# A change to a kernel

A Trainium2 kernel in raw Bass. Each change is traced through the code before it is run; then its result is given, and at the end why.

## The inputs

From the reference program:

~~~python
D_MODEL = 1024
BATCH = 1
SEQ = 1024
DEPTH = 1
DEC_BATCH = 1
DEC_SEQ = 32
PAST_LEN = 512
CHUNK = 64
N_META = 16
D_RG = 1024
N_RG_HEADS = 16
RG_HEAD_DIM = D_RG // N_RG_HEADS
RG_CONV = 4
RG_C = 8.0
D_CV = 1024
CV_CONV = 31
D_MIX = D_RG + D_CV
D_IN = 2 * D_RG + 3 * D_CV
EPS = 1e-6
kernel_name = 'hymba_rglru_conformer_stream_step'
_drawn_inputs = setup_inputs
def setup_inputs(seed: int = 0) -> dict:
    key = jax.random.key(seed)
    ks = jax.random.split(key, 24)
    f32 = jnp.float32
    nrm = lambda k, s, sc: jax.random.normal(k, s, f32) * sc
    u = jax.random.uniform(ks[12], (DEPTH, D_RG), f32, 0.9, 0.999)
    a0 = u ** (1.0 / RG_C)
    lam = jnp.log(a0) - jnp.log1p(-a0)
    return {
        'x_prompt': nrm(ks[0], (BATCH, SEQ, D_MODEL), 1.0),
        'x_sample': nrm(ks[1], (DEC_BATCH, DEC_SEQ, D_MODEL), 1.0),
        'state_rg_h': nrm(ks[2], (DEPTH, DEC_BATCH, D_RG), 0.5),
        'state_rg_conv': nrm(ks[3], (DEPTH, DEC_BATCH, RG_CONV - 1, D_RG), 1.0),
        'state_cv_conv': nrm(ks[4], (DEPTH, DEC_BATCH, CV_CONV - 1, D_CV), 0.5),
        'meta_tokens': nrm(ks[5], (N_META, D_MODEL), 1.0),
        'pre_norm_g': 1.0 + nrm(ks[6], (DEPTH, D_MODEL), 0.02),
        'w_in': nrm(ks[7], (DEPTH, D_MODEL, D_IN), D_MODEL ** -0.5),
        'rg_conv_w': nrm(ks[8], (DEPTH, RG_CONV, D_RG), RG_CONV ** -0.5),
        'rg_conv_b': nrm(ks[9], (DEPTH, D_RG), 0.02),
        'rg_wa': nrm(ks[10], (DEPTH, N_RG_HEADS, RG_HEAD_DIM, RG_HEAD_DIM), RG_HEAD_DIM ** -0.5),
        'rg_ba': nrm(ks[11], (DEPTH, D_RG), 0.02),
        'rg_wx': nrm(ks[13], (DEPTH, N_RG_HEADS, RG_HEAD_DIM, RG_HEAD_DIM), RG_HEAD_DIM ** -0.5),
        'rg_bx': nrm(ks[14], (DEPTH, D_RG), 0.02),
        'rg_lambda': lam,
        'cv_conv_w': nrm(ks[15], (DEPTH, CV_CONV, D_CV), CV_CONV ** -0.5),
        'cv_conv_b': nrm(ks[16], (DEPTH, D_CV), 0.02),
        'cv_ln_g': 1.0 + nrm(ks[17], (DEPTH, D_CV), 0.02),
        'cv_ln_b': nrm(ks[18], (DEPTH, D_CV), 0.02),
        'cv_w_pw2': nrm(ks[19], (DEPTH, D_CV, D_CV), D_CV ** -0.5),
        'cv_b_pw2': nrm(ks[20], (DEPTH, D_CV), 0.02),
        'w_out': nrm(ks[21], (DEPTH, D_MIX, D_MODEL), D_MIX ** -0.5),
        'post_norm_g': 1.0 + nrm(ks[22], (DEPTH, D_MODEL), 0.02),
    }
def setup_inputs(seed=0):
    import zlib
    import numpy as np
    out = dict(_drawn_inputs(seed))
    spreads = {}
    factors = {'rg_ba': 8.0,
     'rg_bx': 8.0,
     'cv_conv_b': 2.737,
     'cv_ln_g': 4.788,
     'cv_ln_b': 5.623,
     'cv_b_pw2': 3.459,
     'post_norm_g': 3.99}
    for name, (base, spread) in spreads.items():
        noise = np.random.default_rng([zlib.crc32(name.encode()), seed]).standard_normal(out[name].shape)
        drawn = base * np.exp(spread * noise) if base else spread * noise
        out[name] = __import__('jax').numpy.asarray(drawn.astype(out[name].dtype))
    for name, factor in factors.items():
        out[name] = (out[name] * factor).astype(out[name].dtype)
    return out
~~~

## The kernel

This version passes the check below. Parts that the changes do not touch are left out, as marked.

~~~python
from contextlib import ExitStack
import numpy as np
import concourse.bass as bass
from concourse import mybir
from concourse.alu_op_type import AluOpType as ALU
F32 = mybir.dt.float32
F32R = mybir.dt.float32r
ACT = mybir.ActivationFunctionType
P = 128
D = 1024
KT = D // P
META, SEQ, DEC = 16, 1024, 32
T = META + SEQ + DEC
TO = SEQ + DEC
# ... lines 15 to 17 left out
assert sum(n for _, n in XCH) == T and 3 * OCH == TO
RW = 4
RPAD = RW - 1
R_SAMPLE_IN = RPAD + META + SEQ + RPAD
R_LEN = 1080
R_CH = R_LEN // 3
R_SAMPLE = R_SAMPLE_IN - RPAD
R_IN = R_LEN + RPAD
assert R_SAMPLE + DEC <= R_LEN
CW = 31
CPAD = CW - 1
V_SAMPLE_IN = CPAD + META + SEQ + CPAD
V_IN = V_SAMPLE_IN + DEC
C_LEN = SEQ + CPAD + DEC
C_SAMPLE = SEQ + CPAD
C_CH = C_LEN // 3
assert 3 * C_CH == C_LEN and META + C_LEN + CPAD == V_IN
P_CW, P_RW, P_RB, P_BA, P_BX, P_LAM, P_CB, P_LG, P_LB, P_B2, P_PG, P_H0, P_RS, P_CS = (
    0, 31, 35, 36, 37, 38, 39, 40, 41, 42, 43, 44, 45, 48)
PAR = P_CS + CPAD
# ... lines 38 to 40 left out
NOUT = O_CS + CPAD
# ... lines 42 to 45 left out
BANK = {"g": [2, 3, 4], "v": [0, 1, 2], "gr": [3, 4, 0], "x": [1, 2, 3], "gc": [4, 0, 1]}
GATE_BANK = [(4, 0), (0, 1), (1, 2)]
ACC_BANK = 5
FIRST_BANK = {"g": [4, 5, 6], "v": [1, 2, 3]}
X_BANK = [0, 2, 4, 0, 2, 0, 2, 0, 2]
GAIN_BANK = 6
# ... lines 52 to 54 left out
MEAN_BANK, VAR_BANK = 5, 2
# ... lines 56 to 65 left out
N_IN = NS * KT
N_PW = N_IN
N_OUT = N_IN + KT
LATE_PW, LATE_OUT = 0, KT
SQ_SLOT = [0, 1, 2, 3, 1, 4, 3, 2]
# ... lines 71 to 77 stand in the diff
def build(nc, x_prompt, x_sample, state_rg_h, state_rg_conv, state_cv_conv, meta_tokens, pre_norm_g,
          w_in, rg_conv_w, rg_conv_b, rg_wa, rg_ba, rg_wx, rg_bx, rg_lambda, cv_conv_w, cv_conv_b,
          cv_ln_g, cv_ln_b, cv_w_pw2, cv_b_pw2, w_out, post_norm_g,
          y_prompt, y_sample, rg_h_p, rg_c_p, cv_c_p, rg_h_s, rg_c_s, cv_c_s):
# ... lines 82 to 108 left out
    WHI = [w_hi[:, 0], w_hi[:, 1], w2_hi[:, :, :]]
    WLO = [w_lo[:, 0], w_lo[:, 1], w2_lo[:, :, :]]
# ... lines 111 to 127 left out
    rb = put("rb", [R_LEN])
# ... lines 129 to 132 left out
    rg_x = put("rg_x", [R_LEN])
    rg_xh = put("rg_xh", [R_LEN], F32R)
    y_rg = put("y_rg", [TO])
    silu_gc = put("silu_gc", [TO])
# ... lines 137 to 146 left out
    tanh_g = put("tanh_g", [T])
    cv_in = put("cv_in", [2, V_IN])
# ... lines 149 to 156 left out
    silu_l = at("silu_l", [2, TO], F32, cv_bufs)
    state_rows = at("state_rows", [D], F32, rstd_at)
    assert arena + 4 * KT * TO <= cv_bufs
    yr = at("yr", [KT, TO], F32, arena)
# ... lines 161 to 179 left out
    ps = nc.alloc_psum_tensor("ps", [P, 8, 512], F32)
    acc = ps[:, ACC_BANK:8, :].rearrange("p b n -> p (b n)")[:, 0:C_LEN]
    silu_spill = nc.dram_tensor("silu_spill", [KT, P, TO], F32, kind="Internal").ap()
    yr_spill = nc.dram_tensor("yr_spill", [KT, P, TO], F32, kind="Internal").ap()
    ctx = ExitStack()
    with ctx:
        def sem(name):
            return ctx.enter_context(nc.semaphore(name))
# ... lines 188 to 205 left out
        pads = sem("pads")
        w_loaded = [sem("w_loaded0"), sem("w_loaded1")]
        sp_steps = sem("sp_steps")
        w_his = sem("w_his")
        w_los = sem("w_los")
        late_los = sem("late_los")
        proj = sem("proj")
        g_read = sem("g_read")
        v_copied = sem("v_copied")
        one_added = sem("one_added")
        glu_done = sem("glu_done")
        x_read = sem("x_read")
        gc_read = sem("gc_read")
        gr_read = sem("gr_read")
# ... lines 220 to 229 left out
        rtaps = sem("rtaps")
        rgxh = sem("rgxh")
# ... lines 232 to 242 left out
        y_done = sem("y_done")
# ... lines 244 to 256 left out
        csum_ahead = sem("csum_ahead")
        ln_rstd = sem("ln_rstd")
        z_done = sem("z_done")
# ... lines 260 to 265 stand in the diff
        silu_loaded = [sem("silu_loaded0"), sem("silu_loaded1")]
        pw = sem("pw")
        yc = sem("yc")
# ... lines 269 to 291 left out
        first = P - META
        x_tiles = [[(0, meta_tokens, 0, META), (META, xp_v, 0, first)]]
        for t in range(1, 8):
            x_tiles.append([(0, xp_v, first + (t - 1) * P, P)])
        x_tiles.append([(0, xp_v, SEQ - META, META), (META, xs_v, 0, DEC)])
        x_rows = [P] * 8 + [META + DEC]
        NX = len(x_tiles)
        x_dmas = [len(t) for t in x_tiles]
        assert first + 7 * P == SEQ - META
        def x_landed(t):
            return 16 * sum(x_dmas[u] for u in range(t % 4, t + 1, 4))
        out_tiles = [[(640, P), (768, P), (896, P), (SEQ, DEC)], [(256, P), (384, P), (512, P)],
# ... lines 304 to 311 left out
        def _(sp):
# ... lines 313 to 317 left out
            def load_w(slot, src):
                sp.dma_start(wstage[:, slot], src).then_inc(w_loaded[slot], 16)
# ... lines 320 to 347 left out
            def spill_y(c):
                sp.wait_ge(y_done, 2 * c + 2)
                after_reg_wait()
                sp.dma_start(yr_spill[bass.ds(c, 1)], y_rg[:, :]).then_inc(yr_out, 16)
# ... lines 352 to 391 left out
            with sp.Fori(0, 2) as p:
                for h in range(2):
                    sp.wait_ge(yc, p * 2 + h + 1)
# ... lines 395 to 404 left out
            for h in range(2):
                sp.wait_ge(yc, 4 + h + 1)
# ... lines 407 to 415 left out
            for j, tiles in enumerate(out_tiles):
                for i, (c0, rows) in enumerate(tiles):
                    n = tile_base[j] + i
                    src, r0 = (xp_v, c0) if c0 < SEQ else (xs_v, 0)
                    if X_AFTER[n] == 1:
                        sp.wait_ge(last_half, 1)
                    elif X_AFTER[n] == 2:
# ... lines 423 to 425 left out
            for j, tiles in enumerate(out_tiles):
                for i, (c0, rows) in enumerate(tiles):
                    n = tile_base[j] + i
                    dst, r0 = (y_prompt[0], c0) if c0 < SEQ else (y_sample[0], 0)
# ... lines 430 to 439 left out
        def _(pool):
# ... lines 441 to 447 left out
            TT = pool.tensor_tensor
            def take_wait():
                pool.sem_inc(pool_steps, 1)
            def w_lo_part(slot, stage, n):
                pool.wait_ge(w_his, n)
                TT(WLO[slot], wstage[:, stage], WHI[slot], ALU.subtract).then_inc(w_los, 1)
            def add_one(d):
                pool.wait_ge(g_read, 2 * d + 2)
                take_wait()
# ... lines 457 to 463 stand in the diff
            def rg_low(c):
                pool.wait_ge(rgxh, c + 1)
                if not (isinstance(c, int) and c == 0):
                    pool.wait_ge(h_done, 2 * c)
                TT(rg_xl[:, :], rg_x[:, :], rg_xh[:, :], ALU.subtract).then_inc(rgxl, 1)
            def y_part(c, gr_reads=None):
                pool.wait_ge(h_done, 2 * c + 2)
                pool.wait_ge(gr_read, gr_reads or 2 * c + 2)
                TT(y_rg[:, 0:SEQ], rb[:, META:META + SEQ], y_rg[:, 0:SEQ], ALU.mult).then_inc(y_done, 1)
                TT(y_rg[:, SEQ:TO], rb[:, R_SAMPLE:R_SAMPLE + DEC], y_rg[:, SEQ:TO], ALU.mult)\
                    .then_inc(y_done, 1)
            def sum_channels(k):
# ... lines 476 to 479 left out
                TT(total, total, conv_out[:, bass.ds(k, 1), :], ALU.add).then_inc(csummed, 1)
            def lo_of(i, c0, k, slot):
                w_lo_part(slot, w_stage(c0, k), w_number(i, c0, k))
            def tile(i, c0, fst=False, last=False):
                c, b = i * 2 + c0, c0 % 2
                if fst:
                    w_lo_part(1, 1, 4)
# ... lines 487 to 489 left out
                add_one(c + 1)
                lo_of(i, c0, W_X, WSLOT["x"])
                conv_input(c + 1, 1 - b)
                lo_of(i, c0, W_GC, WSLOT["gc"])
                if not fst:
                    y_part(c - 1)
                    if isinstance(c, int) and c == 2:
                        pool.wait_ge(conv_done, 2)
                        TT(csum[:, :], conv_out[:, 0, :], conv_out[:, 1, :], ALU.add).then_inc(csummed, 1)
                    elif not (isinstance(c, int) and c == 1):
# ... lines 500 to 505 left out
            pool.wait_ge(w_loaded[0], 16)
            pool.tensor_copy(WHI[0], wstage[:, 0]).then_inc(w_his, 1)
            w_lo_part(0, 0, 1)
# ... lines 509 to 513 left out
            for m, w in enumerate((rg_wa, rg_wx)):
                for b in range(2):
                    pool.dma_start(gate_w[64 * b:64 * b + 64, (m + b) % 2],
                                   w[0].rearrange("(c b) i j -> b i c j", b=2)[b]).then_inc(gatew_loaded, 16)
            w_lo_part(1, 1, 2)
            pool.wait_ge(par_turned, 1)
            pool.memset(rg_in[:, 0:RPAD], 0.0).then_inc(pads, 1)
# ... lines 521 to 529 stand in the diff
            with pool.Fori(1, 2) as i:
                tile(i, 1)
                tile(i, 2)
            tile(0, 5)
            tile(0, 6, last=True)
            w_lo_part(WSLOT["x"], 1, N_IN - 2)
            w_lo_part(WSLOT["gc"], 0, N_IN - 1)
            sum_channels(KT - 2)
            w_lo_part(WSLOT["gr"], 1, N_IN)
            for n, (a, b, squares) in enumerate(SQ_POOL):
# ... lines 540 to 546 stand in the diff
            for dst, row, n in ((rg_h_p[0], O_HP, 1), (rg_h_s[0], O_HS, 1), (rg_c_p[0, 0], O_RP, RPAD),
                                (rg_c_s[0, 0], O_RS, RPAD), (cv_c_p[0, 0], O_CP, CPAD),
                                (cv_c_s[0, 0], O_CS, CPAD)):
                pool.dma_start(dst, state_rows[row:row + n, :]).then_inc(st_out, 16)
            pool.wait_ge(st_out, 16 * 6)
        @block.tensor
        def _(pe):
# ... lines 554 to 557 left out
            def chunk(s, j, bank=None, between={}):
                bank = BANK[s][j] if bank is None else bank
                c0, n = (META + j * OCH, OCH) if s in ("gr", "gc") else XCH[j]
                w = WSLOT[s]
                for k in range(KT):
                    mm = product(ps[:, bank, 0:n], WHI[w][:, k], WLO[w][:, k],
                                 act_hi[:, k, c0:c0 + n], act_lo[:, k, c0:c0 + n], k == 0, k == KT - 1)
                    if k in between:
                        turn_x(between[k])
                mm.then_inc(proj, 1)
            def turn_x(t):
# ... lines 569 to 572 left out
                elif t >= 3:
                    pe.wait_ge(x_lo, t - 2)
                for k in range(KT):
                    mm = pe.transpose(ps[:, X_BANK[t] + k // 4, k % 4 * P:k % 4 * P + rows],
                                      x_norm[0:rows, t % 3, k * P:(k + 1) * P], ident[0:rows, 0:rows])
                mm.then_inc(x_turned, 1)
            def gate_chunk(j, banks):
                cols = slice(j * R_CH, (j + 1) * R_CH)
                for n, (w, x) in enumerate(((gate_h, rg_xh), (gate_h, rg_xl), (gate_l, rg_xh))):
                    for head, bank in enumerate(banks):
                        r = slice(64 * head, 64 * head + 64)
                        mm = pe.matmul(ps[:, bank, 0:R_CH], w[r, :, :].rearrange("p m a -> p (m a)"), x[r, cols],
                                       start=(n == 0), stop=(n == 2))
                        if n == 2:
                            mm.then_inc(gates, 1)
            def tile(c, fst):
                d = c + 1
# ... lines 590 to 598 stand in the diff
                    pe.wait_ge(w_los, n + 1)
                    pe.wait_ge(par_ready, 2)
                    chunk("v", 0)
                    chunk("v", 1)
                else:
# ... lines 604 to 615 left out
                    pe.wait_ge(g_read, 2 * d + 1)
# ... lines 617 to 621 left out
                pe.wait_ge(g_read, 2 * d + 1)
                chunk("v", 2)
                if not fst:
                    pe.wait_ge(w_los, n + 2)
                    chunk("gr", 0)
                    pe.wait_ge(g_read, 2 * d + 2)
                    chunk("gr", 1)
                    pe.wait_ge(v_copied, 3 * d + 1)
                    chunk("gr", 2)
                else:
                    pe.wait_ge(v_copied, 3 * d + 1)
                pe.wait_ge(w_los, c * NS + 5)
                chunk("x", 0)
                pe.wait_ge(v_copied, 3 * d + 3)
                chunk("x", 1)
                if fst:
                    pe.wait_ge(g_read, 2 * d + 1)
                else:
                    pe.wait_ge(gr_read, 2 * c - 1)
                chunk("x", 2)
                pe.wait_ge(w_los, c * NS + 6)
                if fst:
                    pe.wait_ge(g_read, 2 * d + 2)
                chunk("gc", 0)
                if not fst:
                    pe.wait_ge(gr_read, 2 * c)
# ... lines 648 to 652 left out
            for j in range(2):
                mm = pe.matmul(ps[:, GAIN_BANK + j, :], ones[0:1, :], g_row[0:1, j * 512:(j + 1) * 512],
                               start=True, stop=True)
            mm.then_inc(gain_spread, 1)
            pe.wait_ge(consts, 4)
# ... lines 658 to 664 stand in the diff
                chunk("g", j, FIRST_BANK["g"][j], between=between)
            pe.wait_ge(par_loaded, 16 * (len(par_src) + 2))
            for k in range(KT):
                mm = pe.transpose(ps[:, 7 * (k // 4), k % 4 * P:k % 4 * P + PAR],
                                  par_rows[0:PAR, k * P:(k + 1) * P], ident[0:PAR, 0:PAR])
            mm.then_inc(par_turned, 1)
            pe.wait_ge(w_los, 2)
            for j in range(3):
                chunk("v", j, FIRST_BANK["v"][j])
# ... lines 674 to 691 left out
            pe.wait_ge(gr_read, 2 * c - 1)
# ... lines 693 to 695 left out
            for j in range(3):
                mm = pe.matmul(ps[:, MEAN_BANK + j, 0:C_CH], mean_w[:, :], csum[:, j * C_CH:(j + 1) * C_CH],
                               start=True, stop=True)
            mm.then_inc(mean_done, 1)
            pe.wait_ge(gr_read, 2 * c)
# ... lines 701 to 722 left out
            def last_gates(j):
                pe.wait_ge(gr_read, 2 * KT + 1)
                pe.wait_ge(rgxl, KT)
                pe.wait_ge(gwl, KT)
                pe.wait_ge(gates_read, 6 * (KT - 1) + 2 * j)
                gate_chunk(j, TAIL_GATE_BANK)
# ... lines 729 to 731 left out
            for k in range(KT):
                pe.wait_ge(v_lo, 2 * k + 2)
                for e in range(2):
                    if k == 0 and e == 1:
                        pe.wait_ge(gr_read, 2 * KT + 1)
                    for j in range(3):
# ... lines 738 to 744 stand in the diff
                    pe.wait_ge(cv_saved, 2 * KT)
                    pe.wait_ge(rg_saved, 2 * KT)
                    pe.wait_ge(h_saved, 2 * KT)
                    for k in range(KT):
                        mm = pe.transpose(ps[0:NOUT, k // 4, k % 4 * P:(k % 4 + 1) * P],
                                          states[:, k, :], ident[:, :])
                    mm.then_inc(st_turned, 1)
                pe.wait_ge(late_los, LATE_PW + e + 1)
                pe.wait_ge(yc, e - 1)
# ... lines 754 to 760 stand in the diff
            def o_steps(h, k, j, start, stop):
                hi, lo = halves[h]
                c0, n = YCH[j]
# ... lines 764 to 766 left out
            def turn_out(e, j, fst):
# ... lines 768 to 770 left out
                for i, (c0, rows) in enumerate(out_tiles[j]):
                    mm = pe.transpose(ps[0:rows, 4 + j, i * P:(i + 1) * P],
                                      o_c[:, j % 2, i * P:i * P + rows], ident[:, :])
                mm.then_inc(o_turned, 1)
            def earlier_sums(j):
# ... lines 776 to 778 left out
                for i, (c0, rows) in enumerate(out_tiles[j]):
                    pe.matmul(ps[0:rows, 7, i:i + 1], ssq[:, c0:c0 + rows], mean_w[:, 0:1],
                              start=(i == 0), stop=False, skip_group_check=True)
            def last_sums(j):
                pe.wait_ge(last_sqd, j + 1)
                for i, (c0, rows) in enumerate(out_tiles[j]):
                    mm = pe.matmul(ps[0:rows, 7, i:i + 1], last_sq[:, i * P:i * P + rows], mean_w[:, 0:1],
                                   start=False, stop=True, skip_group_check=True)
                mm.then_inc(ss_done, 1)
            def o_tile(e, first):
                for h in range(2):
                    pe.wait_ge(late_los, e * 2 + LATE_OUT + 1 + h)
                    for j in range(3):
                        if h == 0:
                            pe.wait_ge(o_sq, e * 3 - 2 + j)
                        for k in range(KT):
                            mm = o_steps(h, k, j, h == 0 and k == 0, h == 1 and k == KT - 1)
                            if h == 1 and j > 0 and k == 2:
                                turn_out(e, j - 1, False)
                        if h == 0 and j == 2:
                            mm.then_inc(half_done, 1)
                        if h == 0 and j == 0:
                            turn_out(e - 1, 2, first)
                        if h == 1:
                            mm.then_inc(oproj, 1)
            def last_o_tile():
                e = KT - 1
                for j in range(3):
                    pe.wait_ge(o_sq, e * 3 - 2 + j)
                    for h in range(2):
                        if j == 0:
                            pe.wait_ge(late_los, e * 2 + LATE_OUT + 1 + h)
                        for k in range(KT):
                            mm = o_steps(h, k, j, h == 0 and k == 0, h == 1 and k == KT - 1)
# ... lines 813 to 817 left out
                        if h == 0 and j == 0:
                            mm.then_inc(last_half, 1)
                            turn_out(e - 1, 2, False)
# ... lines 821 to 827 stand in the diff
                for k in range(KT):
                    pe.wait_ge(yl, h * KT + k + 1)
                    for j in range(3):
                        mm = o_steps(h, k, j, h == 0 and k == 0, h == 1 and k == KT - 1)
                        if h == 1 and k == KT - 1:
                            mm.then_inc(oproj, 1)
                if h == 0:
                    mm.then_inc(half_done, 1)
# ... lines 836 to 842 left out
        def _(act):
# ... lines 844 to 846 left out
            def w_hi_part(slot, stage):
                A(WHI[slot], wstage[:, stage], ACT.Copy).then_inc(w_his, 1)
# ... lines 849 to 879 left out
            act.wait_ge(w_loaded[1], 16)
            w_hi_part(1, 1)
# ... lines 882 to 887 left out
            def gate_tanh(d):
                fst = isinstance(d, int) and d == 0
                n = 0 if fst else 6 if isinstance(d, int) and d == 1 else d * (3 * NS) - 12
                bank = (FIRST_BANK if fst else BANK)["g"][0]
                act.wait_ge(proj, n + 2)
                if not fst:
                    act.wait_ge(glu_done, 2 * d)
                A(tanh_g[:, 0:716].rearrange("p (j n) -> p j n", j=2), ps[:, bank:bank + 2, 0:358], ACT.Tanh,
                  scale=0.5).then_inc(g_read, 1)
                act.wait_ge(proj, n + 3)
                A(tanh_g[:, 716:T], ps[:, bank + 2, 0:356], ACT.Tanh, scale=0.5).then_inc(g_read, 1)
            def cv_setup(d, b, reuse):
# ... lines 900 to 904 left out
                A(cv_in[:, b:b + 1, CPAD + META + SEQ:V_SAMPLE_IN],
                  par[:, bass.ds(d, 1), P_CS:P_CS + CPAD], ACT.Copy, scale=2.0).then_inc(cv_state_set, 1)
            def copy_v(d, b):
                fst = isinstance(d, int) and d == 0
                n = 3 if fst else 9 if isinstance(d, int) and d == 1 else d * (3 * NS) - 9
                banks = (FIRST_BANK if fst else BANK)["v"]
                act.wait_ge(proj, n + 2)
                A(cv_in[:, b, CPAD:CPAD + 716].rearrange("p (j n) -> p j n", j=2),
                  ps[:, banks[0]:banks[0] + 2, 0:358], ACT.Copy).then_inc(v_copied, 1)
                act.wait_ge(proj, n + 3)
                A(cv_in[:, b, CPAD + 716:CPAD + META + SEQ], ps[:, banks[2], 0:324], ACT.Copy).then_inc(v_copied, 1)
                A(cv_in[:, b, V_SAMPLE_IN:V_IN], ps[:, banks[2], 324:356], ACT.Copy).then_inc(v_copied, 1)
            def rg_setup(c, b, fst, reuse):
# ... lines 918 to 927 left out
                if not fst:
                    act.wait_ge(rg_saved, 2 * c)
                    act.wait_ge(rtaps, 3 * c)
                A(rg_in[:, RPAD + META + SEQ:R_SAMPLE_IN], par_rg[:, b, P_RS:P_RS + RPAD], ACT.Copy)\
# ... lines 932 to 935 left out
            def rg_input_pair(c, n, banks):
                act.wait_ge(proj, n + 2)
                A(rg_in[:, RPAD:RPAD + 716].rearrange("p (j n) -> p j n", j=2),
                  ps[:, banks[0]:banks[0] + 2, 0:358], ACT.Copy).then_inc(x_read, 1)
            def rg_input_end(c, b, n, fst, banks):
                act.wait_ge(proj, n + 3)
                A(rg_in[:, RPAD + 716:RPAD + META + SEQ], ps[:, banks[2], 0:324], ACT.Copy).then_inc(x_read, 1)
                A(rg_in[:, R_SAMPLE_IN:R_SAMPLE_IN + DEC], ps[:, banks[2], 324:356], ACT.Copy).then_inc(x_read, 1)
# ... lines 944 to 947 left out
                A(rg_x[:, :], rg_in[:, 0:R_LEN], ACT.Identity, scale=par_rg[:, b, P_RW:P_RW + 1],
                  bias=par_rg[:, b, P_RB:P_RB + 1]).then_inc(rtap0, 1)
            def rg_high(c):
                act.wait_ge(rtaps, 3 * c + 3)
                A(rg_xh[:, :], rg_x[:, :], ACT.Copy).then_inc(rgxh, 1)
            def silu_chunk(out, bank, done):
                A(out, ps[:, bank, 0:OCH], ACT.Silu).then_inc(done, 1)
            def silu_pair(out, bank, done):
                A(out.rearrange("p (j n) -> p j n", j=2), ps[:, bank:bank + 2, 0:OCH], ACT.Silu).then_inc(done, 1)
            def gates_chunk(c, b, j, banks):
                cols = slice(j * R_CH, (j + 1) * R_CH)
                for head, bank in enumerate(banks):
                    own, other = slice(64 * head, 64 * head + 64), slice(64 - 64 * head, 128 - 64 * head)
                    act.wait_ge(gates, 6 * c + 2 * j + head + 1)
                    A(ra[own, cols], ps[own, bank, 0:R_CH], ACT.Tanh, scale=0.5,
                      bias=par_rg[own, b, Q_BA:Q_BA + 1])
                    A(rd[own, cols], ps[other, bank, 0:R_CH], ACT.Tanh, scale=0.5,
                      bias=par_rg[other, b, Q_BX:Q_BX + 1]).then_inc(gates_read, 1)
            def decay(c, b, fst):
                act.wait_ge(gates_read, 6 * c + 6)
                if not fst:
                    act.wait_ge(h_saved, 2 * c)
                    act.wait_ge(y_done, 2 * c)
                A(rb[:, :], ra[:, :], ACT.Tanh, scale=par_rg[:, b, Q_SP:Q_SP + 1],
# ... lines 972 to 977 left out
            def hi_of(i, c0, k, slot, done):
                act.wait_ge(w_loaded[w_stage(c0, k)], w_landings(i, c0, k))
                act.wait_ge(proj, done)
                take_wait()
                w_hi_part(slot, w_stage(c0, k))
            def silu_gr(n, banks, c):
                act.wait_ge(proj, n + 2)
                if not (isinstance(c, int) and c == 0):
                    act.wait_ge(yr_out, c * 16)
                silu_pair(y_rg[:, 0:2 * OCH], banks[0], gr_read)
            def silu_gr_end(n, bank):
                act.wait_ge(proj, n + 3)
                silu_chunk(y_rg[:, 2 * OCH:TO], bank, gr_read)
            def tile(i, c0, fst=False, last=False):
                c, b, n = i * 2 + c0, c0 % 2, chunks_before(i, c0)
                if fst:
                    act.wait_ge(w_loaded[1], 32)
                    w_hi_part(1, 1)
                    act.preload_act_table(ACT.Silu)
                    gate_tanh(c + 1)
                else:
                    hi_of(i, c0, W_V, WSLOT["v"], n)
                    hi_of(i, c0, W_GR, WSLOT["gr"], n)
# ... lines 1001 to 1003 left out
                    act.wait_ge(proj, n + 2)
                    act.wait_ge(glu_done, 2 * c + 2)
                    A(tanh_g[:, 0:716].rearrange("p (j n) -> p j n", j=2), ps[:, 2:4, 0:358], ACT.Tanh,
                      scale=0.5).then_inc(g_read, 1)
                    gates_chunk(c - 1, 1 - b, 1, GATE_BANK[1])
                    act.wait_ge(proj, n + 3)
                    A(tanh_g[:, 716:T], ps[:, 4, 0:356], ACT.Tanh, scale=0.5).then_inc(g_read, 1)
# ... lines 1011 to 1015 left out
                copy_v(c + 1, 1 - b)
# ... lines 1017 to 1025 left out
                act.wait_ge(proj, n + 13)
# ... lines 1027 to 1030 left out
                act.wait_ge(proj, n + 15)
                silu_pair(silu_gc[:, OCH:TO], BANK["gc"][1], gc_read)
            gate_tanh(0)
            act.wait_ge(w_loaded[0], 32)
            w_hi_part(0, 0)
# ... lines 1036 to 1042 stand in the diff
            with act.Fori(1, 2) as i:
                tile(i, 1)
                tile(i, 2)
            tile(0, 5)
# ... lines 1047 to 1049 left out
            act.wait_ge(w_loaded[1], 16 * 19)
            w_hi_part(WSLOT["x"], 1)
            act.wait_ge(w_loaded[0], 16 * 20)
            act.wait_ge(proj, n)
            w_hi_part(WSLOT["gc"], 0)
# ... lines 1055 to 1062 left out
            act.wait_ge(w_loaded[1], 16 * 20)
            act.wait_ge(proj, n + 3)
            w_hi_part(WSLOT["gr"], 1)
# ... lines 1066 to 1068 left out
            def centred_square(k):
                act.wait_ge(centred, k + 1)
                if k in (4, 6, 7):
                    act.wait_ge(sq_paired, {4: 1, 6: 2, 7: 3}[k])
                A(sqs[:, SQ_SLOT[k], :], conv_out[:, k, :], ACT.Square).then_inc(squared, 1)
# ... lines 1074 to 1085 stand in the diff
            silu_chunk(silu_gc[:, 2 * OCH:TO], LAST_BANK["gc"][2], gc_read)
            act.wait_ge(w_loaded[1], 16 * 21)
            w_hi_part(1, 1)
            act.preload_act_table_set("natural_log_exp_and_others")
# ... lines 1090 to 1096 left out
            def pw_weight(e):
                act.wait_ge(w_loaded[e % 2], 16 * (21 + e // 2))
                w_hi_part(e % 3, e % 2)
            def last_silu(j):
                act.wait_ge(proj, n + 10 + j)
                act.wait_ge(yr_out, 16 * c)
                A(y_rg[:, j * OCH:(j + 1) * OCH], ps[:, LAST_BANK["gr"][j], 0:OCH], ACT.Silu)\
                    .then_inc(gr_read, 1)
# ... lines 1105 to 1108 left out
            def normed_high(k):
                act.wait_ge(ln_silu, k + 1)
                if k > 0:
                    act.wait_ge(proj, 3 * N_IN)
                hi = v0_hi if k == 0 else act_hi[:, k]
                A(hi[:, 0:SEQ], conv_out[:, k, 0:SEQ], ACT.Copy).then_inc(v_hi, 1)
                A(hi[:, SEQ:TO], conv_out[:, k, C_SAMPLE:C_LEN], ACT.Copy).then_inc(v_hi, 1)
# ... lines 1116 to 1126 left out
            act.wait_ge(pw, 1)
            pw_weight(3)
            act.wait_ge(pw, 2)
# ... lines 1130 to 1133 left out
            for j in (1, 2):
                act.wait_ge(pw, j + 2)
# ... lines 1136 to 1139 left out
            act.wait_ge(pw, KT - 3)
# ... lines 1141 to 1143 left out
                A(state_rows[0:NOUT, i * 512:(i + 1) * 512], ps[0:NOUT, i, :], ACT.Copy)\
                    .then_inc(st_rows, 1)
            act.wait_ge(pw, KT - 1)
            act.wait_ge(w_loaded[0], 16 * (21 + KT // 2))
# ... lines 1148 to 1160 stand in the diff
            n_loads = [21 + KT // 2, 21 + KT // 2]
            def o_chunk(e, j, fst):
                c0, n = YCH[j]
# ... lines 1164 to 1173 left out
            def o_tile(e, fst):
                act.wait_ge(half_done, e + 1)
                act.wait_ge(w_loaded[0], e * 16 + 16 * (n_loads[0] + 1))
                w_hi_part(0, 0)
                for j in range(3):
                    o_chunk(e, j, fst)
                    if j == 1 and not fst:
                        act.wait_ge(oproj, e * 3 + 3)
                        act.wait_ge(w_loaded[1], e * 16 + 16 * (n_loads[1] + 1))
                        w_hi_part(1, 1)
                if fst:
                    act.wait_ge(w_loaded[1], 16 * (n_loads[1] + 1))
                    w_hi_part(1, 1)
# ... lines 1187 to 1202 left out
            def roots(j):
# ... lines 1204 to 1206 left out
                if j == 0:
                    A(rs_o[0:DEC, 0, 3:4], ps[0:DEC, 7, 3:4], ACT.Sqrt, bias=eps_col[0:DEC, :]).then_inc(ss_root, 1)
# ... lines 1209 to 1218 left out
        def _(dve):
            STT, TT, TS = dve.scalar_tensor_tensor, dve.tensor_tensor, dve.tensor_scalar
            def w_lo_part(slot, stage, hi_count):
                dve.wait_ge(w_his, hi_count)
                TT(WLO[slot], wstage[:, stage], WHI[slot], ALU.subtract).then_inc(late_los, 1)
            def x_norm_part(t):
# ... lines 1225 to 1232 left out
                STT(out=x_norm[0:rows, t % 3, :], in0=x_in[0:rows, t % 4, :], scalar=sums[0:rows, t:t + 1],
                    in1=ps[0:rows, GAIN_BANK:GAIN_BANK + 2, :].rearrange("p b n -> p (b n)"), op0=ALU.mult,
                    op1=ALU.mult).then_inc(x_normed, 1)
            def x_lo_part(t):
# ... lines 1237 to 1240 left out
                TT(act_lo[:, :, t * P:t * P + rows], src, act_hi[:, :, t * P:t * P + rows],
# ... lines 1242 to 1262 left out
            TT(z, lam, neg, ALU.max).then_inc(der, 1)
# ... lines 1264 to 1277 left out
            TS(par[:, :, Q_NSP], poly, -8.0, None, ALU.mult).then_inc(der, 1)
            TS(par[:, :, Q_CW:Q_CW + CW], par[:, :, P_CW:P_CW + CW], 0.5, None, ALU.mult).then_inc(der, 1)
            TS(par[:, :, Q_BA:Q_BA + 2], par[:, :, P_BA:P_BA + 2], 0.5, None, ALU.mult).then_inc(der, 1)
# ... lines 1281 to 1283 left out
            def tap(d, b, k):
                src, w = cv_in[:, b, META + k:META + k + C_LEN], par_cv[:, b, Q_CW + k:Q_CW + k + 1]
                if k > 0:
                    dve.wait_ge(taps, d * CPAD + k)
                if k == 0:
                    TS(acc, src, w, par_cv[:, b, P_CB:P_CB + 1], ALU.mult, ALU.add).then_inc(taps, 1)
                elif k < CPAD:
                    STT(out=acc, in0=src, scalar=w, in1=acc, op0=ALU.mult,
                        op1=ALU.add).then_inc(taps, 1)
                else:
                    STT(out=conv_out[:, bass.ds(d, 1), :].rearrange("p a n -> p (a n)"), in0=src, scalar=w,
                        in1=acc, op0=ALU.mult, op1=ALU.add).then_inc(conv_done, 1)
# ... lines 1296 to 1298 left out
            def conv_start(d, b, fst):
# ... lines 1300 to 1303 left out
                dve.wait_ge(glu_done, 2 * d + 2)
                some_taps(d, b, 0, 2)
                for o, i in ((O_CP, META + SEQ), (O_CS, V_IN - CPAD)):
                    TS(states[:, bass.ds(d, 1), o:o + CPAD], cv_in[:, b:b + 1, i:i + CPAD],
                       0.5, None, ALU.mult).then_inc(cv_saved, 1)
                tap(d, b, 2)
            def gate_low(c):
                dve.wait_ge(gwh, c + 1)
                TT(gate_l[:, :, :], gate_w[:, :, bass.ds(c, 1), :].rearrange("p m a j -> p m (a j)"),
                   gate_h[:, :, :], ALU.subtract).then_inc(gwl, 1)
            def rtap(c, b, k):
                if k == 1:
                    dve.wait_ge(rtap0, c + 1)
                else:
                    dve.wait_ge(rtaps, 3 * c + k - 1)
                STT(out=rg_x[:, :], in0=rg_in[:, k:k + R_LEN], scalar=par_rg[:, b, P_RW + k:P_RW + k + 1],
                    in1=rg_x[:, :], op0=ALU.mult, op1=ALU.add).then_inc(rtaps, 1)
            def b_part(c):
                dve.wait_ge(root_done, c + 1)
                TT(rc[:, :], rc[:, :], rd[:, :], ALU.mult).then_inc(b_done, 1)
            def scan(c, b):
                dve.wait_ge(b_done, c + 1)
                dve.tensor_tensor_scan(rb[:, 0:META + SEQ], ra[:, 0:META + SEQ], rc[:, 0:META + SEQ], 0.0,
                                       ALU.mult, ALU.add).then_inc(h_done, 1)
                dve.tensor_tensor_scan(rb[:, R_SAMPLE:R_SAMPLE + DEC], ra[:, R_SAMPLE:R_SAMPLE + DEC],
                                       rc[:, R_SAMPLE:R_SAMPLE + DEC], par_rg[:, b, P_H0:P_H0 + 1],
                                       ALU.mult, ALU.add).then_inc(h_done, 1)
            def save_h(c):
                dve.wait_ge(h_done, 2 * c + 2)
                for o, i in ((O_HP, META + SEQ - 1), (O_HS, R_SAMPLE + DEC - 1)):
                    dve.tensor_copy(states[:, bass.ds(c, 1), o:o + 1],
                                    rb[:, i:i + 1].rearrange("p (a n) -> p a n", a=1)).then_inc(h_saved, 1)
            def save_rg(c):
                dve.wait_ge(x_read, 3 * c + 3)
                for o, i in ((O_RP, META + SEQ), (O_RS, R_SAMPLE_IN + DEC - RPAD)):
                    dve.tensor_copy(states[:, bass.ds(c, 1), o:o + RPAD],
                                    rg_in[:, i:i + RPAD].rearrange("p (a n) -> p a n", a=1)).then_inc(rg_saved, 1)
            def ix_part(c):
                dve.wait_ge(gates_read, 6 * c + 6)
                STT(out=rd[:, :], in0=rd[:, :], scalar=1.0, in1=rg_x[:, :], op0=ALU.add,
                    op1=ALU.mult).then_inc(ix_done, 1)
            def q_part(c):
                dve.wait_ge(a2_done, c + 1)
                dve.wait_ge(ix_done, c + 1)
                STT(out=rc[:, :], in0=rc[:, :], scalar=1.0, in1=rb[:, :], op0=ALU.add,
                    op1=ALU.mult).then_inc(q_done, 1)
            def rg_conv(c, b):
                for k in range(1, RW):
                    rtap(c, b, k)
                gate_low(c)
            def rg_steps(d, k):
                for c in range(KT - 1):
                    if RTAPS_AT[c] == (d, k):
                        rg_conv(c, c % 2)
                        save_rg(c)
# ... lines 1359 to 1366 left out
            def conv(d):
# ... lines 1368 to 1370 left out
                for k in range(3, CW):
                    rg_steps(d, k)
                    if d == KT - 1 and k == CPAD:
                        dve.wait_ge(csummed, KT - 2)
                        STT(out=csum[:, :], in0=cv_in[:, b, META + k:META + k + C_LEN],
# ... lines 1376 to 1381 stand in the diff
            dve.wait_ge(cv_saved, 2 * KT)
            dve.wait_ge(conv_done, KT)
            dve.wait_ge(csum_ahead, 1)
            TT(csum[:, :], csum[:, :], acc, ALU.add).then_inc(csummed, 1)
# ... lines 1386 to 1388 left out
            for k in range(KT):
                t = conv_out[:, k, :].rearrange("p (j n) -> p j n", j=3)
                TT(t, t, ps[:, MEAN_BANK:MEAN_BANK + 3, 0:C_CH], ALU.subtract).then_inc(centred, 1)
            for n, (p, q, squares) in enumerate(SQ_DVE):
# ... lines 1393 to 1405 stand in the diff
            def normed_low(k):
                hi, lo = (v0_hi, v0_lo) if k == 0 else (act_hi[:, k], act_lo[:, k])
                dve.wait_ge(v_hi, 2 * k + 2)
                TT(lo[:, 0:SEQ], conv_out[:, k, 0:SEQ], hi[:, 0:SEQ], ALU.subtract).then_inc(v_lo, 1)
# ... lines 1410 to 1430 stand in the diff
                dve.wait_ge(pw, k + 1)
                dve.wait_ge(silu_loaded[h], k // 2 * 16 + 16)
                STT(out=conv_out[:, k:k + 1, 0:TO].rearrange("p a (j n) -> p (a j) n", j=3),
                    in0=ps[:, PW_BANK[h]:PW_BANK[h] + 3, 0:OCH], scalar=par[:, k, P_B2:P_B2 + 1],
                    in1=silu_l[:, h].rearrange("p (j n) -> p j n", j=3), op0=ALU.add,
                    op1=ALU.mult).then_inc(yc, 1)
            def yc_low(k):
# ... lines 1438 to 1443 stand in the diff
            for k in range(2, KT - 1):
                pw_out(k)
                if k < KT - 3:
                    w_lo_part((k + 3) % 3, (k + 1) % 2, N_PW + k + 4)
                if k == 3:
                    ix_part(c)
                    q_part(c)
                    b_part(c)
# ... lines 1452 to 1464 stand in the diff
            def place(e, j):
                dve.wait_ge(o_turned, e * 3 + j + 1)
                n = 3 if j < 2 else 2
                if j == 0:
                    dve.tensor_copy(o_tok[0:DEC, 3:4, bass.ds(e * P, P)], ps[0:DEC, 4:5, n * P:(n + 1) * P])
                dve.tensor_copy(o_tok[:, tile_base[j]:tile_base[j] + n, bass.ds(e * P, P)],
                                ps[:, 4 + j, 0:n * P].rearrange("p (a n) -> p a n", n=P)).then_inc(o_placed, 1)
            def add_squares(e, j, fst):
# ... lines 1473 to 1476 left out
                else:
                    dve.wait_ge(o_ssq, e * 3 + j - 2)
                    TT(ssq[:, c0:c0 + n], ssq[:, c0:c0 + n], ps[:, 3, 0:n], ALU.add).then_inc(o_ssq, 1)
            w_lo_part(0, 0, N_OUT + 3)
# ... lines 1481 to 1483 left out
            w_lo_part(1, 1, N_OUT + 4)
            for j in range(2):
                place(0, j)
            with dve.Fori(1, KT - 1) as e:
                place(e - 1, 2)
                w_lo_part(0, 0, e * 2 + N_OUT + 3)
# ... lines 1490 to 1492 left out
                w_lo_part(1, 1, e * 2 + N_OUT + 4)
# ... lines 1494 to 1496 left out
            def rstd(j):
# ... lines 1498 to 1500 left out
                if j == 0:
                    dve.reciprocal(rs_o[0:DEC, 1, 3:4], rs_o[0:DEC, 0, 3:4]).then_inc(ss_rs, 1)
            def y_part(j, i, a0, a1):
                n, rows = tile_base[j] + i, out_tiles[j][i][1]
                dve.wait_ge(o_placed, 3 * e + j + 1)
                dve.wait_ge(xr_loaded[j], 16 * len(out_tiles[j]))
                dve.wait_ge(ss_rs, j + 2)
                o = o_tok[0:rows, n].rearrange("p (a n) -> p a n", a=4)[:, a0:a1]
                STT(out=o, in0=o, scalar=rs_o[0:rows, 1, n:n + 1], in1=X_HOME[n][0:rows, a0:a1],
                    op0=ALU.mult, op1=ALU.add).then_inc(y_ready, 1)
            place(e - 1, 2)
            for j in range(2):
                place(e, j)
                rstd(j)
                for i in range(len(out_tiles[j])):
                    y_part(j, i, 0, 4)
            place(e, 2)
            rstd(2)
            for i in range(2):
                for a in (0, 2):
                    y_part(2, i, a, a + 2)
# ... lines 1522 to 1524 left out
_OUTS = [(1, SEQ, D), (1, DEC, D), (1, 1, D), (1, 1, RPAD, D), (1, 1, CPAD, D),
         (1, 1, D), (1, 1, RPAD, D), (1, 1, CPAD, D)]
def kernel(**inputs):
# ... lines 1528 to 1535 left out
    for i, shape in enumerate(_OUTS):
# ... lines 1537 to 1540 left out
~~~

## The check

Each version is built for the chip and then run in the instruction-level simulator with its race detector on. The run must end, and the outputs must be finite and agree with the reference within bounds. A version can fail by a data race, a semaphore race, a deadlock, NaN or inf, wrong values, a read of memory that it has not written, or a refusal by the build. The simulator fills memory that was never written with NaN and refuses most reads of bytes that still belong to an earlier tile.

## Change 1, to the kernel above

~~~diff
--- before.py
+++ after.py
@@ -71,7 +71,7 @@
 SQ_POOL = [(0, 1, 2), (2, 3, 4), (0, 2, 4)]
 SQ_DVE = [(1, 4, 6), (3, 2, 8), (1, 3, 8), (0, 1, 8)]
 DER_STEPS = 22
-RTAPS_AT = [(0, 26), (1, 29), (3, 4), (4, 10), (5, 15), (6, 16), (7, 16)]
+RTAPS_AT = [(0, 26), (1, 29), (3, 3), (4, 6), (5, 15), (6, 14), (7, 16)]
 IXQ_AT = [(1, 12), (2, 17), (3, 23), (4, 29), (6, 0), (7, 0), None]
 SCAN_AT = [(1, 17), (2, 22), (3, 28), (5, 3), (6, 0), (7, 8), None]
 YCH = [(640, 416), (256, 384), (0, 256)]
@@ -260,6 +260,7 @@
         ln_silu = sem("ln_silu")
         v_hi = sem("v_hi")
         v_lo = sem("v_lo")
+        v_used = sem("v_used")
         st_turned = sem("st_turned")
         st_rows = sem("st_rows")
         st_out = sem("st_out")
@@ -457,7 +458,7 @@
                 pool.tensor_scalar(tanh_g[:, :], tanh_g[:, :], 1.0, None, ALU.add).then_inc(one_added, 1)
             def conv_input(d, b):
                 pool.wait_ge(v_copied, 3 * d + 3)
-                pool.wait_ge(one_added, d + 1)
+                pool.wait_ge(one_added, d)
                 for lo, hi, src in ((CPAD, CPAD + META + SEQ, tanh_g[:, 0:META + SEQ]),
                                     (V_SAMPLE_IN, V_IN, tanh_g[:, META + SEQ:T])):
                     TT(cv_in[:, b, lo:hi], src, cv_in[:, b, lo:hi], ALU.mult).then_inc(glu_done, 1)
@@ -521,9 +522,7 @@
             pool.memset(rg_in[:, R_SAMPLE_IN + DEC:R_IN + 1], 0.0).then_inc(pads, 1)
             pool.memset(cv_in[:, :, 0:CPAD], 0.0).then_inc(pads, 1)
             pool.wait_ge(pads, 3)
-            add_one(0)
             w_lo_part(0, 0, 3)
-            conv_input(0, 0)
             tile(0, 0, fst=True)
             tile(0, 1)
             tile(0, 2)
@@ -540,7 +539,6 @@
                 pool.wait_ge(squared, squares)
                 pool.wait_ge(sq_paired, n)
                 TT(sqs[:, a, :], sqs[:, a, :], sqs[:, b, :], ALU.add).then_inc(sq_paired, 1)
-            y_part(KT - 2)
             rg_low(KT - 1)
             y_part(KT - 1, 2 * KT + 1)
             pool.wait_ge(st_rows, 2)
@@ -590,9 +588,9 @@
                 n = 3 if fst else c * NS + 2
                 pe.wait_ge(w_los, n)
                 if fst:
-                    pe.wait_ge(v_copied, 1)
+                    pe.wait_ge(v_copied, 3)
                     chunk("g", 0)
-                    pe.wait_ge(v_copied, 3)
+                    pe.wait_ge(glu_done, 2)
                     chunk("g", 1)
                     pe.wait_ge(g_read, 2)
                     chunk("g", 2)
@@ -658,7 +656,7 @@
             for t in range(4):
                 turn_x(t)
             pe.wait_ge(w_los, 1)
-            for j, between in enumerate(({2: 4, 5: 5, 7: 6}, {1: 8}, {})):
+            for j, between in enumerate(({0: 4, 2: 5, 5: 6}, {1: 8}, {})):
                 if j == 1:
                     turn_x(7)
                 pe.wait_ge(x_lo, 3 * j + 3)
@@ -738,7 +736,6 @@
                         mm = pw_product(e, k, j)
                     if k == KT - 1:
                         mm.then_inc(pw, 1)
-            last_gates(0)
             for e in range(2, KT):
                 if e == KT - 1:
                     pe.wait_ge(gates_read, 6 * KT)
@@ -754,7 +751,9 @@
                 for k in range(KT):
                     for j in range(3):
                         mm = pw_product(e, k, j)
-                    if e in (3, 4) and k == 2:
+                    if e == KT - 1 and k < KT - 1:
+                        mm.then_inc(v_used, 1)
+                    if (e, k) in ((2, 4), (3, 2), (4, 2)):
                         last_gates(e - 2)
                 mm.then_inc(pw, 1)
             halves = [(act_hi, yc_lo), (act_lo, yr_lo)]
@@ -821,7 +820,7 @@
                     mm.then_inc(oproj, 1)
                 last_sums(2)
                 turn_out(e, 2, False)
-            pe.wait_ge(yc, KT)
+            pe.wait_ge(yc, KT - 1)
             pe.wait_ge(st_rows, 2)
             for h in range(2):
                 pe.wait_ge(late_los, LATE_OUT + 1 + h)
@@ -1036,7 +1035,6 @@
             act.wait_ge(pads, 3)
             act.wait_ge(der, DER_STEPS)
             cv_setup(0, 0, False)
-            copy_v(0, 0)
             tile(0, 0, fst=True)
             tile(0, 1)
             tile(0, 2)
@@ -1074,12 +1072,13 @@
             for k in range(3):
                 centred_square(k)
             rg_input_end(c, 1, n + 3, False, LAST_BANK["x"])
-            for k in range(3, KT):
+            for k in range(3, KT - 1):
                 centred_square(k)
             act.preload_act_table(ACT.Silu)
             act.wait_ge(proj, n + 8)
             act.wait_ge(sgc_out, 16 * c)
             silu_pair(silu_gc[:, 0:2 * OCH], LAST_BANK["gc"][0], gc_read)
+            centred_square(KT - 1)
             act.wait_ge(w_loaded[0], 16 * 21)
             w_hi_part(0, 0)
             act.wait_ge(proj, n + 9)
@@ -1148,13 +1147,15 @@
             w_hi_part(0, 0)
             act.wait_ge(yc, 1)
             A(act_hi[:, 0, 0:TO], conv_out[:, 0, 0:TO], ACT.Copy).then_inc(yh, 1)
-            act.wait_ge(pw, KT)
             for k in range(1, KT):
+                if k < KT - 1:
+                    act.wait_ge(v_used, k + 1)
+                else:
+                    act.wait_ge(pw, KT)
                 act.wait_ge(yc, k + 1)
                 A(act_hi[:, k, 0:TO], conv_out[:, k, 0:TO], ACT.Copy).then_inc(yh, 1)
-                if k == 3:
-                    act.wait_ge(w_loaded[1], 16 * (21 + KT // 2))
-                    w_hi_part(1, 1)
+            act.wait_ge(w_loaded[1], 16 * (21 + KT // 2))
+            w_hi_part(1, 1)
             act.wait_ge(yr_in, 16)
             for k in range(KT):
                 A(act_lo[:, k, 0:TO], yr[:, k, :], ACT.Copy).then_inc(yh, 1)
@@ -1376,6 +1377,20 @@
                             scalar=par_cv[:, b, Q_CW + k:Q_CW + k + 1], in1=csum[:, :], op0=ALU.mult,
                             op1=ALU.add).then_inc(csum_ahead, 1)
                     tap(d, b, k)
+            def first_input(o, n, t, bank):
+                return STT(out=cv_in[:, 0, o:o + n], in0=tanh_g[:, t:t + n], scalar=1.0, in1=bank,
+                           op0=ALU.add, op1=ALU.mult)
+            dve.wait_ge(pads, 3)
+            dve.wait_ge(g_read, 2)
+            vb = FIRST_BANK["v"]
+            dve.wait_ge(proj, 5)
+            STT(out=cv_in[:, 0, CPAD:CPAD + 716].rearrange("p (j n) -> p j n", j=2),
+                in0=tanh_g[:, 0:716].rearrange("p (j n) -> p j n", j=2), scalar=1.0, in1=ps[:, vb[0]:vb[0] + 2, 0:358],
+                op0=ALU.add, op1=ALU.mult).then_inc(v_copied, 3)
+            dve.wait_ge(proj, 6)
+            first_input(CPAD + 716, 324, 716, ps[:, vb[2], 0:324]).then_inc(glu_done, 1)
+            first_input(V_SAMPLE_IN, DEC, META + SEQ, ps[:, vb[2], 324:356]).then_inc(glu_done, 1)
+            dve.wait_ge(v_copied, 3)
             for d in range(KT):
                 conv(d)
             c = KT - 1
@@ -1393,13 +1408,16 @@
                 dve.wait_ge(squared, squares)
                 dve.wait_ge(sq_added, n)
                 if n == 1:
+                    for k in range(1, RW):
+                        rtap(c, 1, k)
                     dve.wait_ge(sq_paired, len(SQ_POOL))
                 TT(sqs[:, p, :], sqs[:, p, :], sqs[:, q, :], ALU.add).then_inc(sq_added, 1)
             b_part(c - 1)
             scan(c - 1, 0)
             save_h(c - 1)
-            w_lo_part(0, 0, N_PW + 1)
-            w_lo_part(1, 1, N_PW + 2)
+            dve.wait_ge(gr_read, 2 * c)
+            TT(y_rg[:, 0:SEQ], rb[:, META:META + SEQ], y_rg[:, 0:SEQ], ALU.mult).then_inc(y_done, 1)
+            TT(y_rg[:, SEQ:TO], rb[:, R_SAMPLE:R_SAMPLE + DEC], y_rg[:, SEQ:TO], ALU.mult).then_inc(y_done, 1)
             dve.wait_ge(ln_rstd, 4)
             def normed(k):
                 TT(conv_out[:, k, :], conv_out[:, k, :], rstd_b[:, :], ALU.mult).then_inc(z_done, 1)
@@ -1410,21 +1428,15 @@
                 TT(lo[:, SEQ:TO], conv_out[:, k, C_SAMPLE:C_LEN], hi[:, SEQ:TO], ALU.subtract).then_inc(v_lo, 1)
             for k in range(2):
                 normed(k)
+            w_lo_part(0, 0, N_PW + 1)
             normed_low(0)
+            w_lo_part(1, 1, N_PW + 2)
             for k in range(2, 4):
                 normed(k)
             for k in range(1, KT):
                 normed_low(k)
                 if k + 3 < KT:
                     normed(k + 3)
-                if 2 <= k <= 4:
-                    rtap(c, 1, k - 1)
-                elif k == 5:
-                    dve.wait_ge(rtaps, 3 * c + 3)
-                    dve.tensor_copy(rg_xh[:, :], rg_x[:, :]).then_inc(rgxh, 1)
-                elif k == 6:
-                    gate_low(c)
-            save_rg(c)
             w_lo_part(2, 0, N_PW + 3)
             def pw_out(k):
                 h = k % 2
@@ -1438,6 +1450,10 @@
                 dve.wait_ge(yh, k + 1)
                 TT(yc_lo[:, k, 0:TO], conv_out[:, k, 0:TO], act_hi[:, k, 0:TO], ALU.subtract).then_inc(yl, 1)
             pw_out(0)
+            dve.wait_ge(rtaps, 3 * c + 3)
+            dve.tensor_copy(rg_xh[:, :], rg_x[:, :]).then_inc(rgxh, 1)
+            gate_low(c)
+            save_rg(c)
             w_lo_part(0, 1, N_PW + 4)
             pw_out(1)
             w_lo_part(1, 0, N_PW + 5)
@@ -1452,13 +1468,12 @@
                     scan(c, 1)
                     save_h(c)
             w_lo_part(0, 0, N_OUT + 1)
-            yc_low(0)
+            for k in range(KT - 2):
+                yc_low(k)
             pw_out(KT - 1)
-            for k in range(1, 4):
+            for k in range(KT - 2, KT):
                 yc_low(k)
             w_lo_part(1, 1, N_OUT + 2)
-            for k in range(4, KT):
-                yc_low(k)
             for k in range(KT):
                 dve.wait_ge(yh, KT + k + 1)
                 TT(yr_lo[:, k, :], yr[:, k, :], act_lo[:, k, 0:TO], ALU.subtract).then_inc(yl, 1)
~~~

### Trace

1. The hunks, in order.
- `RTAPS_AT`: the tap sites for c=2, 3, 5 move earlier in the vector queue; they touch rg_x, rtaps, gate_l, rg_saved.
- New semaphore `v_used`.
- `conv_input`: waits `one_added` at d instead of d+1.
- Pool start: `add_one(0)` and `conv_input(0, 0)` go. Pool tail: `y_part(KT - 2)` goes.
- PE first tile: g chunks wait v_copied 3 and glu_done 2. PE start: `turn_x` sites move to k=0, 2, 5.
- PE pointwise stage: `last_gates(0)` moves to (e, k) = (2, 4), and v_used is incremented in e=7. The first output tile waits yc 7.
- ACT start: `copy_v(0, 0)` goes. ACT square 7 moves behind a silu. The act_hi copies wait v_used, and `w_hi_part(1, 1)` moves behind them.
- DVE: three fused STTs build cv_in[0]. The last rtaps move into the squares and y for channel 6 is added. The weight lows, rg_xh, gate_low, save_rg and yc_low are reordered.

2. `RTAPS_AT`. c=2 at (3,3): the previous channel's ix is at (2,17) and its scan at (2,22), both earlier. c=3 at (4,6): ix(2) is at (3,23), scan(2) at (3,28). c=5 at (6,14): ix(4) and scan(4) are at (6,0). Each site lies in conv(c+1), whose input comes from tile c, as before. No inversion among these three tables.

3. `one_added`. `add_one(d)` now runs for d=1..7, so after d=1 the count is 1 and `conv_input(1, 1)` waits 1; the last trip gives 7 and waits 7. The counts agree.

4. Does Pool's `w_lo_part(0, 0, 3)` now overwrite WLO[0] under the first g chunks, having lost `add_one(0)`'s wait for g_read 2? It waits w_his 3. The third increment is ACT's `w_hi_part(0, 0)`, queued behind `gate_tanh(0)`, which waits proj 3. The g reads of slot 0 are over by then. Closed.

5. DVE input STTs. The first waits proj 5 (v chunks 0 and 1, banks 1 and 2), the next two wait proj 6 (bank 3). in0 is SBUF and in1 is PSUM, one PSUM tensor input each, which is legal on VectorE. tanh_g has its writer through g_read 2. The written ranges 30:746, 746:1070 and V_SAMPLE_IN:V_IN miss the pads and the state columns. PE writes g(1) chunk 0 into bank 2 after v_copied 3, and chunk 1 into bank 3 after glu_done 2. Bank 4 waits g_read 2. `gate_tanh(1)` overwrites tanh_g after glu_done 2 and proj 8, and proj 8 lies behind v_copied 3. Closed. One STT increments v_copied by 3; the Trainium skill gives 1 as the compute increment, and the printed lines do not show how the build takes a larger one.

6. `copy_v(0, 0)` leaves ACT, and its waits go with it: `act.wait_ge(proj, n + 2)` and `act.wait_ge(proj, n + 3)` with n=3, that is proj 5 and proj 6. What stood behind them? The next ACT work is `tile(0, 0, fst=True)`, which opens with
`act.wait_ge(w_loaded[1], 32)` and `w_hi_part(1, 1)`, a write of WHI[1].
Who still reads WHI[1]? PE's first v chunks: `pe.wait_ge(w_los, 2)`, then `for j in range(3): chunk("v", j, FIRST_BANK["v"][j])`. The second low part is `w_lo_part(1, 1, 2)`, so v is in slot 1, and these chunks raise proj to 4, 5, 6.

7. Does another wait restore proj 6 before that write? On ACT the printed chain is: gate_tanh(0) with proj 2 and proj 3, w_loaded[0] 32, w_hi_part(0,0), pads 3, der 22, cv_setup(0,0), w_loaded[1] 32, w_hi_part(1,1).
- pads come from Pool after par_turned, which PE raises before the v chunks.
- der is the vector engine's parameter arithmetic, queued ahead of the new `dve.wait_ge(proj, 5)`, so it carries no v completion.
- w_loaded[1] 32 is the second load into staging slot 1. Staging is read by the high and low splits (w_his 2, w_los 2), not by matmuls. The SP waits are in left-out lines.
- cv_setup(0,0) has left-out lines; its printed part touches cv_in and par only.
No printed line supplies proj 6. The steady-state path does carry such a wait: `hi_of(..., done)` has `act.wait_ge(proj, done)` before its `w_hi_part`. The first tile's call has none, since copy_v supplied it.

8. The same gap on Pool: tile fst opens with `w_lo_part(1, 1, 4)`, which waits only w_his 4, the increment of that ACT copy. It then writes WLO[1], also read by the first v chunks. Pool's removed conv_input(0,0) had waited v_copied 3, behind proj 6; that order is lost too. So both halves of slot 1 may change while v chunks 0 to 2 read them.

9. The new DVE waits for proj 5 and 6 do not help: ACT reaches glu_done 2 only in `gate_tanh(1)`, after its `w_hi_part(1, 1)`. PE's own g waits also come after the v chunks and order nothing on ACT. With `der` complete while v matmuls run, the next weights land in WHI[1] early. This is a write against a read with nothing between them.

10. PE start: `turn_x` 4, 5, 6 sit earlier within g chunk 0. Their x_lo supply is vector work that takes nothing from proj in the printed lines. Part of turn_x's wait is left out.

11. Tail. v_used rises to 7 over k=0..6 of e=7. ACT's k=1 waits 2 and k=6 waits 7, each after PE's last reads of act_hi[:, k]; k=7 waits pw 8. Closed. DVE does yc_low(0..5) before pw_out(7), needing yh up to 6, hence v_used 6 and yc 6, all available: no cycle. `last_gates(0)` needs rgxl 8, fed by the rg_xh copy after pw_out(0), which needs only pw 1. Closed.

12. y for channel 6 on DVE waits gr_read 14 and sits behind the scan in the queue. Are the scan's results complete? `save_h(c - 1)` waits h_done 14 first. Closed. rg_low(7) on Pool still waits h_done 14.

13. PE's first output tile waits yc 7, not 8, so pw_out(7) may still read PW_BANK[1]. Whether the output banks meet it lies in left-out lines; the verdict does not use it. The same goes for yc_lo's storage and for PE's order around proj n+8 against square 7.

14. Weighing. The earliest and clearest fault is in the first tile: ACT's copy into WHI[1], and Pool's subtract into WLO[1], against PE's first v chunks, after the proj 6 wait left with copy_v(0,0). The race detector should name it before any output is compared. The remaining doubts are a hidden wait in cv_setup or in the SP load, and the increment of 3. The forecast is a data race.

Verdict before the run: it fails with a data race (chance of passing: 17 in 100).

### Result

The version failed with a data race.

~~~text
RaceCondition: Single-core race (core 0)
WRITE(w_hi_54) without proper synchronization with prior op READ(w_hi_54) which is PE instruction #204, but this WRITE is only synchronized with PE instructions through #154.
Prior Instruction I-969 :  PE Matmult out=[dt.float32@ps_set+1536:[[4096, 128], [1, 356]]] in=[dt.float32r@act_lo_50_set+716:[[8576, 128], [1, 356]], dt.float32r@w_hi_54_set+1024:[[2048, 128], [1, 128]]] start_tensor_calc=False stop_tensor_calc=False tile_size=(128, 128) tile_position=(0, 0) 
Current Instruction I-3523 : ACT Activation wait:S[w_loaded1]>=32 out=[dt.float32r@w_hi_54_set+1024:[[2048, 128], [1, 1024]]] in=[dt.float32@wstage_53_set+1024:[[2048, 128], [1, 1024]], 0, 1, 0] func=ActivationFunctionType.Copy  update:S[w_his]++1
~~~

## Trying a fix

Steps 6 to 8 found it: the WRITE of `w_hi_54` at +1024 is ACT's `w_hi_part(1, 1)` under `w_loaded1` >= 32, I-3523; the READ, PE instruction #204, I-969, is the 356-column third `v` chunk. A wait for `proj` 6 restores the order, and Pool's `w_lo_part(1, 1, 4)` follows through `w_his`.

~~~diff
--- before.py
+++ after.py
@@ -991,4 +991,5 @@
                 c, b, n = i * 2 + c0, c0 % 2, chunks_before(i, c0)
                 if fst:
+                    act.wait_ge(proj, 6)
                     act.wait_ge(w_loaded[1], 32)
                     w_hi_part(1, 1)
~~~

The sixth `proj` increment sits on the last first-tile `v` matmul, so both halves of slot 1 change only after their readers. `copy_v(0, 0)` held ACT for the same count at the same place, so no new cycle is expected. The detector stopped early: `yc_lo` storage, the bank that `pw_out(KT - 1)` reads under the output wait of 7, and square 7 behind the silu remain possible second faults, though the printed counts agree. Chance of passing: 77 in 100.

The patched version passed the check.

The pass confirms that ACT's first-tile reload of slot 1 needed the sixth `proj` increment; the patched version was not run on a chip. The patch cures the fault with one wait and undoes no line of the change. It gives up only the unsafe overlap of that reload with the first `v` chunks. Pool needs no second edit. The hunks were run together, so none is proven alone, and the pass shows no second fault in the places that the forecast named.

## Why change 1 failed

The rule, from the code: a weight slot may be rewritten only when the write is ordered after its last reader, by a wait of its own or through another engine's semaphore. Before the change, the `proj` waits of `copy_v(0, 0)` protected both halves of slot 1. `w_loaded[1]` reports the load of the staging slot, not the matmuls' reads.

A chip would be exposed too: engines meet only at semaphores, so an early copy can give the v chunks wrong weights. How often that would happen was not measured.

The trace in hindsight. The forecast was right, and by the real cause. Steps 6 and 7 decided it.

One step is false, off the deciding path. Step 11 says the rg_xh copy "needs only pw 1". `pw_out(0)` also waits silu_loaded[0] at 16, and the copy waits rtaps at 3·7+3 = 24.

Step 8's second fault, Pool's write of WLO[1], is closed in the patched version, because w_his 4 now follows proj 6.

The race settles the doubts about a hidden wait in `cv_setup` or the SP load. The patched version keeps the increment of 3 and the yc 7 wait, so the check accepts both. Steps 10 and 13 rested partly on left-out lines.

To carry over. When work moves to another engine, list the waits deleted with it and check each later write that relied on them, on the old engine or on an engine that follows it through a semaphore, above all a reload of a weight slot whose matmuls may still be reading.
